# A change to a kernel

A Trainium2 kernel in raw Bass. Each change is traced through the code before it is run; then its result is given, and at the end why.

## The inputs

From the reference program:

~~~python
D_MODEL = 1024
BATCH = 1
SEQ = 512
DEPTH = 2
N_MIXERS = 2
CONV_CHANNELS = D_MODEL
CONV_WIDTH = 31
HEAD_DIM = 64
HEADS_PER_GROUP = 4
DILATION_PAIRS = ((128, 1), (512, 4), (2048, 16))
N_GROUPS = len(DILATION_PAIRS)
N_HEADS = N_GROUPS * HEADS_PER_GROUP
D_ATTN = N_HEADS * HEAD_DIM
N_BUCKETS = 32
REL_MAX_DISTANCE = 2048
D_FF = -(-8 * D_MODEL // (3 * 256)) * 256
EPS = 1e-6
N_CONV_LAYERS = (DEPTH + 1) // 2
N_ATTN_LAYERS = DEPTH // 2
NEG_INF = -1e30
DEPTH_2 = 1
RET_HEADS = 8
DSA_HEADS = 8
RET_WIDTH = RET_HEADS * HEAD_DIM
DSA_WIDTH = DSA_HEADS * HEAD_DIM
MIX_WIDTH = RET_WIDTH + DSA_WIDTH
IDX_HEADS = 8
IDX_DIM = 64
TOPK_MAX = 256
RET_CHUNK = 128
Q_BLOCK = 128
D_FF_2 = 2816
CONV_WIDTH_2 = 3
ROPE_THETA = 10000.0
IN_SIZES = (RET_WIDTH, RET_WIDTH, RET_WIDTH, RET_WIDTH,
            DSA_WIDTH, HEAD_DIM, HEAD_DIM,
            IDX_HEADS * IDX_DIM, IDX_DIM, IDX_HEADS)
_drawn_inputs = setup_inputs
def setup_inputs(seed=0):
    out = dict(first_inputs(seed))
    for name, value in second_inputs(seed + 1).items():
        if name != "x":
            out[name + "_2"] = value
    return out
def setup_inputs(seed=0):
    import zlib
    import numpy as np
    out = dict(_drawn_inputs(seed))
    spreads = {}
    factors = {'conv_b_pw1': 2.685,
     'conv_ln_b': 3.103,
     'mix_norm_post_2': 3.507,
     'ffn_norm_pre_2': 3.483,
     'ffn_norm_post_2': 5.084,
     'conv_b_2': 7.058}
    for name, (base, spread) in spreads.items():
        noise = np.random.default_rng([zlib.crc32(name.encode()), seed]).standard_normal(out[name].shape)
        drawn = base * np.exp(spread * noise) if base else spread * noise
        out[name] = __import__('jax').numpy.asarray(drawn.astype(out[name].dtype))
    for name, factor in factors.items():
        out[name] = (out[name] * factor).astype(out[name].dtype)
    return out
~~~

## The kernel

This version passes the check below. Parts that the changes do not touch are left out, as marked.

~~~python
import concourse.bass as bass
from concourse import mybir
from concourse.alu_op_type import AluOpType as ALU
from contextlib import ExitStack
F32 = mybir.dt.float32
F32R = mybir.dt.float32r
ACT = mybir.ActivationFunctionType
AX = mybir.AxisListType
P = 128
SEQ = 512
D_MODEL = 1024
DT = D_MODEL // P
CONV_WIDTH = 31
FF_TILES = 22
FF_HALF = FF_TILES // 2
EPS = 1e-6
COLS = 256
UNIT_K = FF_HALF
FIRST_COLS = DT // 2 * COLS
LAYERS = [("pw1", 8, 8), ("pw2", 4, 8),
          ("gu0a", 11, 8), ("dn0a", 4, 11), ("gu0b", 11, 8), ("dn0b", 4, 11),
          ("qkv", 9, 8), ("wo", 4, 6),
# ... lines 23 to 29 stand in the diff
RET_HEADS = 8
VECS = [("norm_mix0", 8), ("norm_mix1", 8), ("norm_ffn0", 8), ("norm_ffn1", 8), ("final", 8),
        ("b_pw1", 16), ("w_dw", CONV_WIDTH * 8), ("b_dw", 8), ("ln_g", 8), ("ln_b", 8), ("b_pw2", 8),
        ("mix_pre", 8), ("mix_post", 8), ("ffn_pre", 8), ("ffn_post", 8), ("conv3_w", 3 * 44), ("conv3_b", 44), ("masks", 8),
        ("ret_zeta", RET_HEADS), ("ret_carry", RET_HEADS // 2)]
MIX0, FFN0, MIX1, FFN1, FINAL, MIX_POST, FFN_PRE, FFN_POST = range(8)
X_BASE = {FFN0: 0, MIX1: 8, FFN1: 16, FINAL: 24, FFN_PRE: 40}
H_BASE = {MIX0: 0, FFN0: 8, MIX1: 16, FFN1: 24, FINAL: 32, FFN_PRE: 40}
Y_BASE = {MIX_POST: 0, FFN_POST: 8}
SS_ADDS = [4, 7, 7, 7, 7, 5, 7, 5]
POOL_LAST = 2
LN_PAIR = 4
LN_SUMS = [m for m in range(DT) if m != LN_PAIR + 1]
TOKEN_NORMS = [MIX0, MIX_POST, FFN_PRE, FFN_POST]
COPIED_NORMS = [FFN_PRE, FFN_POST]
SS_BASE = [sum(SS_ADDS[:n]) for n in range(8)]
HALF_TOKENS = SEQ // 2
HD = 64
GROUP_HEADS = 4
BUCKETS = 32
NEG = -1e30
DIAG = 384
TOPK = 128
PE_TILES = [(4, 0), (6, 10)]
PE_TAPS = [(m, t) for m, t0 in PE_TILES for t in range(t0, CONV_WIDTH)]
PE_ENDS = [n + 1 for n, (m, t) in enumerate(PE_TAPS) if t == CONV_WIDTH - 1]
DVE_TILES = [(0, 8, CONV_WIDTH), (2, 0, CONV_WIDTH), (3, 0, CONV_WIDTH), (6, 0, 10), (7, 0, CONV_WIDTH)]
DVE_TAPS = [12] * 7
POOL_TILES = [(0, 8), (1, CONV_WIDTH), (5, CONV_WIDTH)]
POOL_STEPS = [(m, t) for m, end in POOL_TILES for t in range(end + (end == CONV_WIDTH))]
POOL_ENDS = [len([x for x in POOL_STEPS if x[0] <= m]) for m, end in POOL_TILES]
SCALED = [n for n, (m, t) in enumerate(POOL_STEPS) if t >= (1 if m == 0 else 2) and t < CONV_WIDTH]
CHUNK, CHUNK_BUFS = 6, 4
CHUNKS = (len(PE_TAPS) + CHUNK - 1) // CHUNK
# ... lines 64 to 114 left out
        self.name, self.n, self.kt, self.base = name, n, kt, base
# ... lines 116 to 143 left out
def build(nc, a, out):
    layers, base = {}, 0
# ... lines 146 to 150 left out
    of_unit = [l for l in order for _ in range(l.n)]
    by_blocks = [layers[name].base + j for name in KINDS for j, kind in enumerate(KINDS[name]) if kind == "S"]
# ... lines 153 to 156 left out
    ctx = ExitStack()
    with ctx:
# ... lines 159 to 200 left out
        T_g = sb("T_g", [P, SEQ])
        T_u = sb("T_u", [P, SEQ])
# ... lines 203 to 213 left out
        E_hi = [sb(f"E_hi{k}", [P, 4, QUARTER], F32R, at=e_at[k]) for k in range(4)]
        E_lo = [sb(f"E_lo{k}", [P, 4, QUARTER], F32R, at=e_at[k] + 4096) for k in range(4)]
        EZ = [sb(f"EZ{k}", [P, 4, QUARTER], at=e_at[k] + 4096) for k in range(4)]
# ... lines 217 to 255 left out
        ISC = sb("ISC", [P, 3, SEQ], at=arena + 59392)
        LEFT = sb("LEFT", [P, 3, SEQ], at=arena + 59392)
        SSUM2 = sb("SSUM2", [P, SEQ], at=arena + 61440)
        SQ2 = sb("SQ2", [P, 2, SEQ], at=arena + 63488)
        WK = sb("WK", [P, SEQ], at=arena + 65536)
        AV = sb("AV", [P, 4, HD], at=arena + 67584)
        LEFT0 = sb("LEFT0", [P, P], at=arena + 68608)
        IW = sb("IW", [P, 4, 8], at=arena + 69632)
        TOP8 = sb("TOP8", [P, 8], at=arena + 69760)
        NEGMAX = sb("NEGMAX", [P, 2, 2], at=arena + 69824)
        DEN = sb("DEN", [P, 2, 2], at=arena + 69856)
        RDEN = sb("RDEN", [P, 2, 2], at=arena + 69888)
        A2 = [sb(f"A2{i}", [P, SEQ], at=tail(i)) for i in range(2)]
        RF = sb("RF", [P, SEQ], at=tail(4))
        XI = sb("XI", [P, RET_HEADS // 2, P], at=xi_at)
        KT = sb("KT", [P, 3, P], at=xi_at + 2048)
        STATE = sb("STATE", [P, 3, HD], at=tail(0) + 2048)
        QX = [sb(f"QX{i}", [P, 3, P], at=tail(5) + 1536 * i) for i in range(2)]
        TS = [sb(f"TS{i}", [P, SEQ], at=tail(2 + i)) for i in range(2)]
        TAP = [SQ[:, 0, :], SQ[:, 1, :], STD[:], T_hid[:], T_u[:], R[:]]
        TAP += [sb(f"TAP{i}", [P, SEQ], at=arena + 32256 + 2048 * i)[:] for i in range(5)]
        CV2 = sb("CV2", [P, SEQ], at=arena + 32256 + 2048 * 5)
        GATE = [T_act, T_g]
        ZERO = sb("ZERO", [P, SEQ], at=arena + 26112)
        UP_hi = sb("UP_hi", [P, 2, PADDED], F32R, at=arena + 17408)
        UP_lo = sb("UP_lo", [P, 2, PADDED], F32R, at=arena + 21760)
        D_hi = [sb(f"D_hi{i}", [P, CHUNK, P], F32R, at=tail(i)) for i in range(3)]
        D_hi.append(sb("D_hi3", [P, CHUNK, P], F32R, at=arena + 26112))
        D_lo = [sb(f"D_lo{i}", [P, CHUNK, P], F32R, at=tail(3 + i)) for i in range(3)]
        D_lo.append(sb("D_lo3", [P, CHUNK, P], F32R, at=arena + 26112 + 3072))
        tap_hi = sb("tap_hi", [P, CONV_WIDTH * DT], F32R, at=arena + 68352)
        tap_lo = sb("tap_lo", [P, CONV_WIDTH * DT], F32R, at=arena + 69344)
        T4 = [T_g, T_u, T_act, T_hid]
        LN_SQ = [SQ[:, 0, :], SQ[:, 1, :], T_u[:], T_act[:]]
# ... lines 290 to 296 stand in the diff
            if isinstance(j, At):
                return vecs[:, bass.ds(j.v(1, o), 1)]
            return vecs[:, o + j:o + j + 1]
        ident, ones, headsum, later = (cmat[:, i, :] for i in range(4))
        def behind(L, u):
            return int(u.parity != L.base % 2)
        def raw_block(b, s, n):
            return W_raw[b][:, 0:DT * COLS].rearrange("p (k s n c) -> p k s n c", s=2, n=2, c=P)[:, :, s, n, :]
        def raw_front(b):
            return W_raw[b][:, 0:DT * COLS].rearrange("p (k s n c) -> p s k n c", s=2, n=2, c=P)[:, :, :, 0, :]
        def front(w):
            return w[:, 0:2 * BLOCK].rearrange("p (s k c) -> p s k c", s=2, c=P)
# ... lines 309 to 316 stand in the diff
            return raw_in[u % 2], 16 * (u // 2) + 16
        def row_stat(kind, t, i, blk, n):
            h = 2 * (t % 2) + i
            if t < 2:
                return ST[:, 0, kind, :].rearrange("p (b h) -> p b h", h=4)[:, blk:blk + n, h:h + 1].rearrange("p b o -> p (b o)")
            return MD[:, t // 2 - 1, blk:blk + n, 4 * kind + h:4 * kind + h + 1].rearrange("p b o -> p (b o)")
        def part(q):
            return slice(q * HALF_TOKENS, (q + 1) * HALF_TOKENS)
        def tokens(ap, blk):
            return ap[:, blk * P:(blk + 1) * P]
        DILATION = (1, 4, 16)
        def permuted(ap, g):
            return ap.rearrange("p (r i) -> p i r", r=DILATION[g]) if g else ap
        def by_step(ap, g):
            return ap.rearrange("p (i r) -> p i r", r=DILATION[g]) if g else ap
        def unpermuted(ap, g):
            if g == 0:
                return ap
            if g == 1:
                return ap.rearrange("p (i b) -> p b i", b=4)
            return ap.rearrange("p (i r) -> p r i", r=16)
        def blocked(ap, g):
            if g == 0:
                return ap
            return ap.rearrange("p (b i) -> p b i", b=4 if g == 1 else 16)
        JOBS = dilated_jobs()
        def sem(name):
            return ctx.enter_context(nc.semaphore(name))
        x_in = [sem(f"x_in{i}") for i in range(4)]
        vec_in = sem("vec_in")
        const2_in = sem("const2_in")
        const_in = sem("const_in")
        eps_set = sem("eps_set")
        raw_in = [sem(f"raw_in{b}") for b in range(2)]
# ... lines 351 to 356 left out
        acc_free = sem("acc_free")
        glu_made = acc_free
# ... lines 359 to 385 left out
        xc_sq = sem("xc_sq")
# ... lines 387 to 393 left out
        x_half = sem("x_half")
# ... lines 395 to 485 left out
        u_lo = sem("u_lo")
        diag_made = sem("diag_made")
        conv_pe = sem("conv_pe")
# ... lines 489 to 496 left out
        gate_summed, SUMMED0 = xc_made, DT + 1
# ... lines 498 to 506 left out
        block = ctx.enter_context(nc.Block())
        gu_base = {f"gu{l}{h}": 22 * l + 11 * k for l in range(3) for k, h in enumerate("ab")}
        @block.sync
        def _(sp):
            def load(L, src, j):
                u = j.plus(L.base)
                b = u.parity
                if u.i is not None or u.c >= 2:
                    if u.i is None and u.c - 2 in by_blocks:
                        sp.wait_ge(slot_lo, SLOT0 + 3 * by_blocks.index(u.c - 2) + 3)
# ... lines 517 to 520 left out
            def swap_kv():
                for i, dst in enumerate((KK, II)):
                    sp.wait_ge(raw_made, i + 1)
                    for lo in (0, HD):
                        sp.dma_start(dst[lo:lo + HD, :], A2[i][0:HD, :]).then_inc(kv_in[i], 16)
                        for q in range(2):
                            sp.dma_start(TSK[lo + 32 * q:lo + 32 * q + 32, i, :],
# ... lines 528 to 549 left out
            for k, L in enumerate(order):
# ... lines 551 to 579 left out
                if L.name in KINDS:
# ... lines 581 to 594 left out
        def _(pe):
# ... lines 596 to 625 left out
            def unit(L, j, x_hi, x_lo, ready=None, between=None, beside_second=None):
                u = j.plus(L.base)
                pe.wait_ge(w_lo, u.v(1, 1))
                if u.i is not None or u.c >= 2:
                    pe.wait_ge(acc_free, u.v(1, -1))
# ... lines 631 to 680 left out
            def last_unit(L):
                u = L.base + L.n - 1
                pe.wait_ge(w_lo, u + 1)
                pe.wait_ge(acc_free, u - 1)
                for q in range(2):
                    if q:
                        pe.wait_ge(acc_free, u)
# ... lines 688 to 717 left out
            def bias_products():
# ... lines 719 to 721 left out
                pe.wait_ge(acc_free, layers["pw2"].base)
# ... lines 723 to 759 left out
            for j in range(1, L.n):
                pe.wait_ge(w_lo, j + 1)
                if j >= 2:
                    pe.wait_ge(acc_free, j - 1)
# ... lines 764 to 772 left out
            pe.wait_ge(acc_free, L.n)
# ... lines 774 to 794 left out
            def three_units(L):
                pe.wait_ge(w_lo, L.base + 2)
                pe.wait_ge(acc_free, L.base)
# ... lines 798 to 827 left out
            def block_product(L, b, i, k, first, last):
                dst = quarters(L, b)[(0, 1, 2, 0, 1, 0, 3)[i]]
# ... lines 830 to 837 left out
                else:
                    m, half = 2 * k + (i in (2, 4)), i == 4
                    cols = slice(QUARTER * half, QUARTER * half + QUARTER)
# ... lines 841 to 845 left out
            def block_unit(L, j, l):
                u = L.base + j
                b, s = u % 2, by_blocks.index(u)
                pe.wait_ge(w_lo, u + 1)
                pe.wait_ge(acc_free, u - 1)
# ... lines 851 to 866 left out
            def mixed(l, name, norm=None):
                L = layers[name]
                for j in range(L.n):
                    if kind(L, j) == "S":
# ... lines 871 to 875 left out
            def feed_forward(l, norm):
                if f"gu{l}a" in KINDS:
# ... lines 878 to 905 left out
            def dilated_scores(n):
# ... lines 907 to 910 left out
                for blk, c, w, keys in blks:
                    for i in range(2):
                        lo = HD * i
                        k = VQK[lo:lo + HD, 12 + t, :]
                        k = k[:, P * keys[0]:P * (keys[-1] + 1)] if t < 2 else tokens(k, blk)
                        last = nc.tensor.matmul(S_BANK[i][:, c:c + w], tokens(VQK[lo:lo + HD, 6 + t, :], blk), k,
# ... lines 917 to 931 left out
            def dilated_values(n):
# ... lines 933 to 938 left out
                for x, (blk, c, key) in enumerate(ch):
                    first = x == 0 or ch[x - 1][0] != blk
                    end = x + 1 == len(ch) or ch[x + 1][0] != blk
                    for i in range(2):
                        lo = HD * i
                        last = nc.tensor.matmul(PV_BANK[lo:lo + HD, blk * P:(blk + 1) * P], VT[:, t, key, lo:lo + HD],
# ... lines 945 to 981 left out
            for j in range(1, L.n):
                u = L.base + j
                pe.wait_ge(w_lo, u + 1)
                if j == 1:
                    pe.wait_ge(acc_free, u - 1)
# ... lines 987 to 1021 left out
            def index_scores(p):
# ... lines 1023 to 1029 left out
                for i in range(2):
                    lo, w = HD * i, P * (b + 1)
                    nc.tensor.matmul(AUX[(2 * p + i) % 4][:, 0:w], IQ[lo:lo + HD, t, b * P:(b + 1) * P],
                                     II[lo:lo + HD, 0:w], start=True, stop=True).then_inc(idx_ps, 1)
# ... lines 1034 to 1080 left out
            def ret_states(t):
                pe.wait_ge(ret_taken, RET_STEPS * t + 2)
                pe.wait_ge(rv_tok, 2 if t < 2 else 4)
                for b in range(3):
                    for i in range(2):
                        lo, c = HD * i, HD * (2 * t + i)
                        last = nc.tensor.matmul(RS_BANK[1][lo:lo + HD, HD * b:HD * (b + 1)], KT[:, b, lo:lo + HD],
                                                RVT[:, b, c:c + HD], start=True, stop=True)
                last.then_inc(ret_ps, 1)
            def ret_scores(t):
                pe.wait_ge(rope_made, (11, 12, 15, 16)[t])
                pe.wait_ge(ret_taken, RET_STEPS * t + 5)
                for b in range(4):
                    for i in range(2):
                        lo = HD * i
                        last = nc.tensor.matmul(tokens(RS_BANK[i], b), RQK[lo:lo + HD, 4 + t, P * b:P * (b + 1)],
                                                RQK[lo:lo + HD, t, P * b:P * (b + 1)], start=True, stop=True)
                        if b == 3:
                            last.then_inc(ret_ps, 1)
            def ret_values(t):
# ... lines 1101 to 1103 left out
                for b in range(4):
                    for i in range(2):
                        lo, c = HD * i, HD * (2 * t + i)
                        nc.tensor.matmul(RO_BANK[lo:lo + HD, P * b:P * (b + 1)], RVT[:, b, c:c + HD], tokens(A2[i], b),
                                         start=(b == 0), stop=False)
                pe.wait_ge(qx_made, t + 1)
                for b in range(1, 4):
                    for i in range(2):
                        lo = HD * i
                        last = nc.tensor.matmul(RO_BANK[lo:lo + HD, P * b:P * (b + 1)], STATE[lo:lo + HD, b - 1, :],
                                                QX[t % 2][lo:lo + HD, b - 1, :], start=False, stop=(b == 3))
# ... lines 1115 to 1165 left out
            for j in range(1, L.n):
                u = L.base + j
                pe.wait_ge(w_lo, u + 1)
                if j == 1:
                    pe.wait_ge(acc_free, u - 1)
# ... lines 1171 to 1174 left out
                        pe.wait_ge(inp_taken, 2 * (j - 1) + half + 1)
                    if (j, half) == (12, 1):
                        pe.wait_ge(a_e, 32)
                    for k in range(L.kt):
                        last = product(u % 2, L, half, k, H_hi, H_lo, INP_BANKS[j][half])
                        if k == L.kt - 1:
                            last.then_inc(acc_ready, 1)
                        beside(SLOTS * j + 8 * half + k)
            L = layers["wout"]
            pe.wait_ge(w_lo, L.base + 1)
            pe.wait_ge(inp_taken, 25)
            for k in (4, 5, 6, 7, 0, 1, 2, 3):
                if k < 4:
                    pe.wait_ge(m_lo_made, k + 1)
                else:
                    pe.wait_ge(a_lo_made, k - 3)
                for half in range(2):
                    last = product(L.base % 2, L, half, k, H_hi, H_lo, first=4, last=3)
                    if k == 3:
                        last.then_inc(acc_ready, 1)
            steps(pe, L.n, lambda j: None if j.i is None and j.c == 0 else unit(L, j, H_hi, H_lo), first=1)
            u = L.base + L.n - 1
            pe.wait_ge(acc_free, u)
            idle_products(PS[2 * ((u + 1) % 2)], 1)
            token_sum(MIX_POST)
            pe.wait_ge(r_made, MIX_POST + 1)
            token_spread(AUX[1], r_ps)
            idle_products(PS[2 * ((u + 1) % 2)], 3)
            feed_forward(2, FFN_PRE)
            last_unit(layers["dn2b"])
            last_sum(1)
            last_spread(1)
        def split_hi(act, L, j):
# ... lines 1208 to 1213 stand in the diff
            n = min(L.kt, DT) * COLS
            act.wait_ge(raw_in[b], u.half(16, 16))
            if u.i is not None or u.c >= 2:
                act.wait_ge(acc_ready, u.v(2, -2))
            i = nc.scalar.activation(W_hi[b][:, 0:n], W_raw[b][:, 0:n], ACT.Copy)
            if L.kt > DT:
                i = nc.scalar.activation(W_hi_tail[behind(L, u)][:], W_raw[b][:, n:n + TAIL], ACT.Copy)
            i.then_inc(w_hi, 1)
        def front_of(act, u):
            act.wait_ge(*raw_of(u))
            act.wait_ge(acc_ready, 2 * u - 2)
            nc.scalar.activation(front(W_hi[u % 2]), raw_front(u % 2), ACT.Copy).then_inc(front_hi, 1)
        def front_sums(act, u):
            b = u % 2
            act.wait_ge(sums_made, SUMS0 + 4 * by_blocks.index(u) + 2)
            nc.scalar.activation(W_hi[b][:, 2 * BLOCK:4 * BLOCK], W_sum[b][:, 2 * BLOCK:4 * BLOCK], ACT.Copy).then_inc(w_hi, 1)
        def slots_of(act, u):
            s, L = by_blocks.index(u), of_unit[u]
            act.wait_ge(acc_ready, max(2 * L.base, 2 * by_blocks[s - 1] + 2 if s else 0))
            for i in range(2):
                act.wait_ge(sums_made, SUMS0 + 4 * s + 3 + i)
                nc.scalar.activation(SLOT_hi[i][:], (SUM4[L.base % 2], SUM3)[i][:], ACT.Copy).then_inc(slot_hi, 1)
            nc.scalar.activation(blocked4(SLOT_hi[2][:]), raw_block(u % 2, 1, 1), ACT.Copy).then_inc(slot_hi, 1)
        @block.scalar
        def _(act):
            act.dma_start(X[:, 2:4, :], a["x"][:, 2:4, :]).then_inc(x_in[1], 16)
            act.dma_start(cmat[:, 0:2, :], a["cmat"][:, 0:2, :]).then_inc(const_in, 16)
            act.dma_start(X[:, 6:8, :], a["x"][:, 6:8, :]).then_inc(x_in[3], 16)
            act.wait_ge(eps_set, 2)
            warms = [0]
            def warm_table(function):
                if warms[0]:
                    act.wait_ge(warmed, warms[0])
# ... lines 1247 to 1295 left out
            for m in range(DT):
# ... lines 1297 to 1301 left out
                if m == 5:
                    hi_of(act, At(1), of_unit[1])
# ... lines 1304 to 1414 left out
            def last_hi(part):
                u = At(layers["wout"].base + layers["wout"].n + 1)
                n = of_unit[u.c].kt * COLS // 2
# ... lines 1418 to 1420 left out
                cols = slice(part * n, part * n + n)
# ... lines 1422 to 1441 left out
                        h_hi(norm, gain, At(m))
                        square(norm, At(m))
                    if j:
                        pair(j - 1, l)
                    even(norm, gain, j, l)
            def mixed_steps(name, l, norm=None):
                L, q0 = layers[name], gu_base[name]
                def silu(j):
                    act.wait_ge(gate_in, q0 + j + 1)
                    nc.scalar.activation(T_act[:], T_g[:], ACT.Silu).then_inc(gate_act, 1)
                def up_out(j):
                    u = L.base + j
                    act.wait_ge(acc_ready, 2 * u + 2)
                    nc.scalar.activation(T_u[:], PS[2 * (u % 2) + 1][:], ACT.Copy).then_inc(acc_free, 1)
                def weights(j, end=False):
                    if kind(L, j) == "P":
                        split_hi(act, L, At(j - 2))
                def take(j, i, dst):
                    u = L.base + j
                    s = by_blocks.index(u)
                    act.wait_ge(*((part_made, PART0 + 5 * s + (1, 2, 4)[i]) if i < 3 else (acc_ready, 2 * u + 1)))
                    nc.scalar.activation(dst, quarters(L, u % 2)[i == 1], ACT.Copy).then_inc(part_taken, 1)
                for j in range(L.n):
                    u = L.base + j
                    last, this, then = (kind(L, j + n) for n in (-1, 0, 1))
                    first = norm is not None and j == 0
                    second = norm is not None and j == 1
                    if first:
                        continue
                    if second:
                        std(norm)
                        weights(2)
                        silu(0)
# ... lines 1475 to 1481 stand in the diff
                    if this == "S":
                        act.wait_ge(gate_act, 8 + q0 + j)
                        take(j, 0, T_g[:, 0:QUARTER])
                    if j:
                        hid_hi(At(j - 1), q0)
                    if this == "S":
                        take(j, 1, T_u[:, QUARTER:SEQ])
                    if then == "S":
                        front_sums(act, u + 1)
                    elif j and not second:
                        weights(j + 1)
                    if this == "S":
                        take(j, 2, T_g[:, QUARTER:SEQ])
                        take(j, 3, T_u[:, 0:QUARTER])
                    silu(j)
                    if this == "P" and then == "S":
                        slots_of(act, u + 1)
                up_out(L.n - 1)
                weights(L.n + 1)
                hid_hi(At(L.n - 1), q0)
            pair_steps("pw2", FFN0, "norm_ffn0", 0)
            mixed_steps("gu0a", 0, FFN0)
            add_steps("dn0a")
            mixed_steps("gu0b", 0)
            add_steps("dn0b", MIX1, "norm_mix1")
            L = layers["qkv"]
            def load_bias():
                act.wait_ge(scr_out, 16)
                t = bias_scratch.tensor
                def diagonals(h, rows, n):
                    return bass.AP(t, h * DIAG + rows - 1, [[12 * DIAG - 1, rows], [DIAG, GROUP_HEADS], [1, n]])
                act.dma_start(B0[:], diagonals(0, P, 2 * P)).then_inc(bias_in, 16)
                act.dma_start(B1[:], diagonals(4, P, P)).then_inc(bias_in, 16)
                act.wait_ge(pads_set, 3)
                for r in range(4):
                    act.dma_start(B2[32 * r:32 * r + 32, :, 32 * r:32 * r + 32], diagonals(8, 32, 32)).then_inc(bias_in, 16)
            def take_values(t):
                act.wait_ge(v_t, t + 1)
# ... lines 1520 to 1567 left out
            mixed_steps("gu1a", 1, FFN1)
            add_steps("dn1a")
            mixed_steps("gu1b", 1)
# ... lines 1571 to 1631 left out
            def keys_by_token(t):
# ... lines 1633 to 1636 left out
                for i in range(2):
                    lo = HD * i
                    nc.scalar.activation(KT[:, :, lo:lo + HD], PS[5][:, 0:3 * P].rearrange("p (b n) -> p b n", b=3)[:, :, lo:lo + HD],
# ... lines 1640 to 1720 left out
            def conv_gate_steps(name, j0, norm=None):
                L, q0 = layers[name], gu_base[name]
                def step(j):
# ... lines 1724 to 1731 left out
                    for i, y in enumerate((T_g, T_u)):
# ... lines 1733 to 1736 left out
                    nc.scalar.activation(T_act[:], T_g[:], ACT.Silu).then_inc(gate_act, 1)
# ... lines 1738 to 1893 left out
                                        XI[:, t:t + 1, :].to_broadcast([P, 3, P]), ALU.mult).then_inc(qx_made, 1)
            for j in ROPE_UNITS[3:]:
                rope(j)
                if INP_KINDS[j] == "rq":
                    for t in ((0, 1), (2, 3))[j == 9]:
                        queries_carried(t)
            add_squares(MIX_POST)
            for m in range(DT):
                add_square(FFN_PRE, At(m))
            nc.gpsimd.memset(GP[:, :, 0:2], 0.0).then_inc(pads_set, 1)
            add_squares(FFN_POST)
            for q in range(2):
                pool.wait_ge(r_copied, COPIED_NORMS.index(FFN_POST) + 1 + q)
                for i in range(POOL_LAST):
                    m, n = DT - POOL_LAST + i, POOL_LAST * q + i
                    pool.wait_ge(act_scaled, len(SCALED) + n + 1)
                    nc.gpsimd.tensor_tensor(Y[:, m, part(q)], Y[:, m, part(q)], R[:, part(q)], ALU.mult).then_inc(pool_tap, 1)
                    pool.wait_ge(pool_tap, len(POOL_STEPS) + n + 1)
                    nc.gpsimd.tensor_tensor(X[:, m, part(q)], X[:, m, part(q)], Y[:, m, part(q)], ALU.add).then_inc(x_pool, 1)
        @block.vector
        def _(dve):
            def h_lo(n, gain, m):
                dve.wait_ge(h_hi_made, m.v(1, H_BASE[n] + 1))
                dst = H_lo[:, bass.ds(m.v(), 1), :].rearrange("p o n -> p (o n)")
                hi = H_hi[:, bass.ds(m.v(), 1), :].rearrange("p o n -> p (o n)").bitcast(F32)
                src = X[:, bass.ds(m.v(), 1), :].rearrange("p o n -> p (o n)")
                scale = vec(gain, m) if gain is not None else FG[:, bass.ds(m.v(), 1)]
                nc.vector.scalar_tensor_tensor(out=dst, in0=src, scalar=scale, in1=hi, op0=ALU.mult,
                                               op1=ALU.subtract).then_inc(h_lo_made, 1)
            def rms(n):
                dve.wait_ge(std_made, n + 1)
                nc.vector.reciprocal(R[:], STD[:]).then_inc(r_made, 1)
                dve.wait_ge(r_made, n + 1)
            def split_lo(L, j):
# ... lines 1928 to 1933 stand in the diff
                n = min(L.kt, DT) * COLS
                dve.wait_ge(w_hi, u.v(1, 1))
                i = nc.vector.tensor_tensor(W_lo[b][:, 0:n], W_raw[b][:, 0:n], W_hi[b][:, 0:n].bitcast(F32), ALU.subtract)
                if L.kt > DT:
                    t = behind(L, u)
                    i = nc.vector.tensor_tensor(W_lo_tail[t][:], W_raw[b][:, n:n + TAIL], W_hi_tail[t][:].bitcast(F32), ALU.subtract)
                i.then_inc(w_lo, 1)
            def first_sums(u):
                b, n = u % 2, 4 * by_blocks.index(u)
                dve.wait_ge(*raw_of(u))
                dve.wait_ge(acc_ready, 2 * u - 2)
                one, two = (blocked4(W_sum[b][:, BLOCK * i:BLOCK * (i + 1)]) for i in (2, 3))
                nc.vector.tensor_tensor(one, raw_block(b, 0, 1), raw_block(b, 1, 1), ALU.add).then_inc(sums_made, 1)
                dve.wait_ge(sums_made, SUMS0 + n + 1)
                nc.vector.tensor_tensor(two, one, raw_block(b, 0, 0), ALU.subtract).then_inc(sums_made, 1)
            def other_sums(u):
                b, n = u % 2, 4 * by_blocks.index(u)
                two = blocked4(W_sum[b][:, 3 * BLOCK:4 * BLOCK])
                dve.wait_ge(sums_made, SUMS0 + n + 2)
                nc.vector.tensor_tensor(blocked4(SUM4[of_unit[u].base % 2][:]), raw_block(b, 1, 0), two, ALU.subtract).then_inc(sums_made, 1)
                nc.vector.tensor_tensor(blocked4(SUM3[:]), raw_block(b, 0, 0), raw_block(b, 0, 1), ALU.subtract).then_inc(sums_made, 1)
            def front_of(u):
                b = u % 2
                dve.wait_ge(front_hi, FRONT0 + by_blocks.index(u) + 1)
                nc.vector.tensor_tensor(front(W_lo[b]), raw_front(b), front(W_hi[b]).bitcast(F32), ALU.subtract)
            def front_sums(u):
                b = u % 2
                dve.wait_ge(w_hi, u + 1)
                dve.wait_ge(sums_made, SUMS0 + 4 * by_blocks.index(u) + 3)
                nc.vector.tensor_tensor(W_lo[b][:, 2 * BLOCK:4 * BLOCK], W_sum[b][:, 2 * BLOCK:4 * BLOCK],
                                        W_hi[b][:, 2 * BLOCK:4 * BLOCK].bitcast(F32), ALU.subtract).then_inc(w_lo, 1)
            def slots_of(u):
                b, s = u % 2, by_blocks.index(u)
                for i in range(2):
                    dve.wait_ge(slot_hi, SLOT_HI0 + 3 * s + i + 1)
                    nc.vector.tensor_tensor(SLOT_lo[i][:], (SUM4[of_unit[u].base % 2], SUM3)[i][:], SLOT_hi[i][:].bitcast(F32),
                                            ALU.subtract).then_inc(slot_lo, 1)
                dve.wait_ge(slot_hi, SLOT_HI0 + 3 * s + 3)
                nc.vector.tensor_tensor(blocked4(SLOT_lo[2][:]), raw_block(b, 1, 1), blocked4(SLOT_hi[2][:]).bitcast(F32),
                                        ALU.subtract).then_inc(slot_lo, 1)
# ... lines 1974 to 2002 left out
            lo_of(At(1), of_unit[1])
# ... lines 2004 to 2065 left out
            nc.vector.reciprocal(T_g[:], STD[:]).then_inc(ln_r, 1)
            dve.wait_ge(ln_r, 1)
            def ln_scale(m):
                nc.vector.tensor_tensor(CV[:, m, :], CV[:, m, :], T_g[:], ALU.mult).then_inc(ln_scaled, 1)
# ... lines 2070 to 2078 left out
            def add_steps(name, x0, norm=None, gain=None, bias=None):
                L = layers[name]
                def step(j):
                    u = j.plus(L.base)
                    b = u.parity
                    for half in range(2):
# ... lines 2085 to 2087 left out
                        if name in scaled:
                            n = 8 * scaled.index(name) + m.c
                            t = (T_g, T_u)[half]
# ... lines 2091 to 2098 left out
                        i.then_inc(x_ready, 1) if x0 is not None else i.then_inc(x_half, 1)
                    if x0 is not None:
                        dve.wait_ge(x_ready, j.v(2, x0 + 2))
                    else:
                        dve.wait_ge(x_half, j.v(2, (0 if name == "dn0a" else 8) + 2))
                    nc.vector.sem_inc(acc_free, 1)
# ... lines 2105 to 2109 left out
            def differences(norm, gain, p, l):
                n = 4 * (4 * l + p)
                one, two = slice(0, QUARTER), slice(QUARTER, SEQ)
                z, x, scale, e = ZB[p % 2], X[:, 2 * p + 1, :], vec(gain, 2 * p + 1), EZ[p]
                dve.wait_ge(z_made, Z0 + 4 * l + p + 1)
                nc.vector.tensor_tensor(e[:, 0, :], z[:, two], z[:, one], ALU.subtract).then_inc(diff_made, 1)
                nc.vector.scalar_tensor_tensor(out=e[:, 2, :], in0=x[:, two], scalar=scale, in1=z[:, two], op0=ALU.mult,
                                               op1=ALU.subtract).then_inc(diff_made, 1)
                dve.wait_ge(diff_made, DIFF0 + n + 1)
                nc.vector.scalar_tensor_tensor(out=e[:, 1, :], in0=x[:, two], scalar=scale, in1=e[:, 0, :], op0=ALU.mult,
                                               op1=ALU.subtract).then_inc(diff_made, 1)
                dve.wait_ge(diff_made, DIFF0 + n + 3)
                nc.vector.scalar_tensor_tensor(out=e[:, 3, :], in0=x[:, one], scalar=scale, in1=e[:, 1, :], op0=ALU.mult,
                                               op1=ALU.subtract).then_inc(diff_made, 1)
            def pair(p, l):
                dve.wait_ge(pair_hi, PAIR_HI0 + 4 * l + p + 1)
                nc.vector.tensor_tensor(E_lo[p][:], EZ[p][:], E_hi[p][:].bitcast(F32), ALU.subtract).then_inc(pair_lo, 1)
            def pair_steps(name, x0, norm, gain, l, bias=None):
                L = layers[name]
                for j in range(L.n):
                    u = L.base + j
                    if j:
                        differences(norm, gain, j - 1, l)
                    for half in range(2):
                        m = 2 * j + half
                        dve.wait_ge(acc_ready, 2 * u + half + 1)
                        x = X[:, m, :]
                        if bias is None:
                            i = nc.vector.tensor_tensor(x, x, PS[2 * (u % 2) + half][:], ALU.add)
                        else:
                            i = nc.vector.scalar_tensor_tensor(out=x, in0=PS[2 * (u % 2) + half][:], scalar=vec(bias, At(m)),
                                                               in1=x, op0=ALU.add, op1=ALU.add)
                        i.then_inc(x_ready, 1)
                    dve.wait_ge(x_ready, x0 + 2 * j + 2)
                    nc.vector.sem_inc(acc_free, 1)
                    for half in range(2):
                        h_lo(norm, gain, At(2 * j + half))
                    split_lo(L, At(j))
                    if j:
# ... lines 2149 to 2176 stand in the diff
                    nc.vector.tensor_tensor(T_hid[:], T_u[:], T_act[:], ALU.mult).then_inc(hid_made, 1)
                def hid_lo(j):
                    dve.wait_ge(hid_hi_made, q0 + j + 1)
                    nc.vector.tensor_tensor(HID_lo[:, j, :], T_hid[:], HID_hi[:, j, :].bitcast(F32),
                                            ALU.subtract).then_inc(hid_lo_made, 1)
                    dve.wait_ge(hid_lo_made, q0 + j + 1)
                def weights(j):
                    if kind(L, j) == "P":
                        split_lo(L, At(j - 2))
                for j in range(L.n):
                    u = L.base + j
                    last, this, then = (kind(L, j + n) for n in (-1, 0, 1))
                    second = norm is not None and j == 1
                    if norm is not None and j == 0:
                        continue
                    if second:
                        rms(norm)
                        gate(0)
                        differences(norm, gain, 3, l)
# ... lines 2196 to 2205 stand in the diff
                        hid_lo(j - 1)
                    if then == "S":
                        front_of(u + 1)
                        other_sums(u + 1)
                        front_sums(u + 1)
                    elif j and not second:
                        weights(j + 1)
                    if second:
                        pair(3, l)
                    gate(j)
                    if this == "P" and then == "S":
                        slots_of(u + 1)
                hid(L.n - 1)
                weights(L.n + 1)
                hid_lo(L.n - 1)
            def hidden(L, j, q0, lo=True):
                dve.wait_ge(gate_act, j.v(1, 8 + q0 + 1))
                nc.vector.tensor_tensor(T_hid[:], T_u[:], T_act[:], ALU.mult).then_inc(hid_made, 1)
                if lo:
                    split_lo(L, j)
                dve.wait_ge(hid_hi_made, j.v(1, q0 + 1))
                k = bass.ds(j.v(), 1)
                hi = HID_hi[:, k, :].rearrange("p o n -> p (o n)").bitcast(F32)
                nc.vector.tensor_tensor(HID_lo[:, k, :].rearrange("p o n -> p (o n)"), T_hid[:], hi,
                                        ALU.subtract).then_inc(hid_lo_made, 1)
                dve.wait_ge(hid_lo_made, j.v(1, q0 + 1))
            pair_steps("pw2", 0, FFN0, "norm_ffn0", 0, bias="b_pw2")
            mixed_steps("gu0a", 0, FFN0, "norm_ffn0")
            add_steps("dn0a", None)
            mixed_steps("gu0b", 0)
            add_steps("dn0b", 8, MIX1, "norm_mix1")
            L = layers["qkv"]
            def taken_qkv(j, half):
                kind, g = QKV_UNITS[j]
# ... lines 2240 to 2243 left out
                if half:
                    dve.wait_ge(qkv_made, 2 * j + 2)
                    nc.vector.sem_inc(acc_free, 1)
# ... lines 2247 to 2363 left out
            mixed_steps("gu1a", 1, FFN1, "norm_ffn1")
            add_steps("dn1a", None)
            mixed_steps("gu1b", 1)
# ... lines 2367 to 2369 left out
            def taken(j, half):
# ... lines 2371 to 2390 left out
                if half:
                    dve.wait_ge(inp_taken, 2 * j + 2)
                    nc.vector.sem_inc(acc_free, 1)
# ... lines 2394 to 2538 left out
            def y_steps(name, y0, add):
                L = layers[name]
                def step(j):
                    u = j.plus(L.base)
                    for half in range(2):
# ... lines 2544 to 2551 left out
                        i.then_inc(x_half, 1) if y0 is None else i.then_inc(y_ready, 1)
                    if y0 is None:
                        dve.wait_ge(x_half, j.v(2, 16 + 2))
                    else:
                        dve.wait_ge(y_ready, j.v(2, y0 + 2))
                    nc.vector.sem_inc(acc_free, 1)
# ... lines 2558 to 2571 left out
            def last_lo(part):
                u = At(layers["wout"].base + layers["wout"].n + 1)
                n = of_unit[u.c].kt * COLS // 2
                dve.wait_ge((w_half, w_hi)[part], (2, u.c + 1)[part])
                cols = slice(part * n, part * n + n)
# ... lines 2577 to 2602 left out
            def conv_gate_steps(name, j0, norm=None):
                L, q0 = layers[name], gu_base[name]
                q = q0 - 44
                def step(j):
# ... lines 2607 to 2621 left out
                    nc.vector.sem_inc(acc_free, 1)
                    for i, y in enumerate((T_g, T_u)):
# ... lines 2624 to 2626 left out
                    for i, y in enumerate((T_g, T_u)):
# ... lines 2628 to 2761 left out
~~~

## The check

Each version is built for the chip and then run in the instruction-level simulator with its race detector on. The run must end, and the outputs must be finite and agree with the reference within bounds. A version can fail by a data race, a semaphore race, a deadlock, NaN or inf, wrong values, a read of memory that it has not written, or a refusal by the build. The simulator fills memory that was never written with NaN and refuses most reads of bytes that still belong to an earlier tile. The race detector takes semaphore waits and drains, with what follows from them, as order. Queue order serves between TensorE's matmuls and transposes, except in the row-tile case below; on another engine it does not order a compute instruction's write after an earlier compute instruction's read, whatever the distance. It also counts as data races, when nothing orders them, two engines on one PSUM bank and 32-partition quadrant, reads included; two matmuls from different row tiles of one tiling mode into one bank and quadrant; and two Pool instructions in which different Q7 cores both read or both write the same 16 partitions, the cores being counted from each operand's start partition. A wait on an engine's compute instruction covers its earlier compute instructions. Most reads of SBUF or PSUM bytes last written under another tensor's name are refused, padding included.

## Change 1, to the kernel above

~~~diff
--- before.py
+++ after.py
@@ -23,7 +23,7 @@
           ("gu1a", 11, 8), ("dn1a", 4, 11), ("gu1b", 11, 8), ("dn1b", 4, 11),
           ("inp", 13, 8), ("wout", 4, 8),
           ("gu2a", 11, 8), ("dn2a", 4, 11), ("gu2b", 11, 8), ("dn2b", 4, 11)]
-KINDS = {"gu0a": "PPPSSSPSSSP", "gu0b": "PPSSSPSSSSP", "gu1a": "PPPSSSPSSSP", "gu1b": "PPSSSPSSSSP"}
+KINDS = {"gu0a": "PPPSSSSSSSP", "gu0b": "SSSSSSSSSSP", "gu1a": "PPPSSSSSSSP", "gu1b": "SSSSSSSSSSP"}
 QUARTER = SEQ // 2
 BLOCK = 4 * P
 PARTS = 7
@@ -290,7 +290,8 @@
         FIRST_SQ = [SSUM[:], SQ[:, 0, :], SQ[:, 1, :], T_g[:], T_u[:], T_act[:], T_hid[:], R[:]]
         bias_scratch = nc.dram_tensor("bias_scratch", (P, 12, DIAG), F32, kind="Internal").ap()
         bias_rows = nc.dram_tensor("bias_rows", (12, DIAG), F32, kind="Internal").ap()
-        PS = [ctx.enter_context(nc.psum_tensor(f"PS{i}", [P, SEQ], F32)) for i in range(8)]
+        PSUM = ctx.enter_context(nc.psum_tensor("PSUM", [P, 8, SEQ], F32))
+        PS = [PSUM[:, i, :] for i in range(8)]
         AUX = PS[4:8]
         def vec(name, j, n=1):
             o = vec_at[name]
@@ -309,8 +310,12 @@
         def blocked4(ap):
             return ap.rearrange("p (k c) -> p k c", c=P)
         def quarters(L, b):
-            a = PS[6:8] if b == L.base % 2 else (PS[5], PS[4])
-            return [x[:, 0:QUARTER] for x in (PS[2 * b], PS[2 * b + 1], a[0], a[1])]
+            x, y = (6, 7) if b == L.base % 2 else (4, 5)
+            return [PSUM[:, i, 0:QUARTER] for i in (y, x, 2 * b, 2 * b + 1)]
+        def two_quarters(L, b, i):
+            lo = 2 * b + i
+            hi = (6 if b == L.base % 2 else 4) + i
+            return PSUM[:, lo:hi + 1:hi - lo, 0:QUARTER]
         def kind(L, j):
             return KINDS[L.name][j] if 0 <= j < L.n else "P"
         def raw_of(u):
@@ -1208,6 +1213,11 @@
             u = j.plus(L.base + 2)
             if u.i is None and u.c >= units:
                 return
+            if u.i is None and u.c in by_blocks:
+                if u.c == of_unit[u.c].base:
+                    front_of(act, u.c)
+                    front_sums(act, u.c)
+                return
             hi_of(act, u, L if u.i is not None else of_unit[u.c])
         def hi_of(act, u, L):
             b = u.parity
@@ -1475,7 +1485,7 @@
                         pair(3, l)
                     if j and last == "P":
                         up_out(j - 1)
-                    if this == "S" and last == "S":
+                    if this == "S" and (last == "S" or j == 0):
                         slots_of(act, u)
                     if then == "S":
                         front_of(act, u + 1)
@@ -1928,6 +1938,13 @@
                 u = j.plus(L.base + 2)
                 if u.i is None and u.c >= units:
                     return
+                if u.i is None and u.c in by_blocks:
+                    if u.c == of_unit[u.c].base:
+                        first_sums(u.c)
+                        front_of(u.c)
+                        other_sums(u.c)
+                        front_sums(u.c)
+                    return
                 lo_of(u, L if u.i is not None else of_unit[u.c])
             def lo_of(u, L):
                 b = u.parity
@@ -2149,28 +2166,26 @@
                         pair(j - 1, l)
             def mixed_steps(name, l, norm=None, gain=None):
                 L, q0 = layers[name], gu_base[name]
-                one, two = slice(0, QUARTER), slice(QUARTER, SEQ)
+                def halves(t):
+                    return t[:].rearrange("p (h n) -> p h n", h=2)
                 def gate(j):
                     u = L.base + j
                     if kind(L, j) == "P":
                         dve.wait_ge(acc_ready, 2 * u + 1)
                         nc.vector.tensor_tensor(T_g[:], PS[2 * (u % 2)][:], R[:], ALU.mult).then_inc(gate_in, 1)
                         return
-                    s, q = by_blocks.index(u), quarters(L, u % 2)
+                    s = by_blocks.index(u)
                     dve.wait_ge(part_made, PART0 + 5 * s + 5)
                     dve.wait_ge(part_taken, TAKEN0 + 4 * s + 3)
-                    nc.vector.tensor_tensor(T_g[:, one], T_g[:, one], q[2], ALU.add).then_inc(gate_summed, 1)
-                    nc.vector.tensor_tensor(T_g[:, two], T_g[:, two], q[1], ALU.add).then_inc(gate_summed, 1)
-                    dve.wait_ge(gate_summed, SUMMED0 + 3 * s + 2)
+                    nc.vector.tensor_tensor(halves(T_g), halves(T_g), two_quarters(L, u % 2, 0), ALU.add).then_inc(gate_summed, 1)
+                    dve.wait_ge(gate_summed, SUMMED0 + s + 1)
                     nc.vector.tensor_tensor(T_g[:], T_g[:], R[:], ALU.mult).then_inc(gate_in, 1)
                 def up(j):
                     u = L.base + j
-                    s, q = by_blocks.index(u), quarters(L, u % 2)
+                    s = by_blocks.index(u)
                     dve.wait_ge(part_taken, TAKEN0 + 4 * s + 4)
-                    nc.vector.tensor_tensor(T_u[:, two], T_u[:, two], q[0], ALU.add).then_inc(gate_summed, 1)
                     dve.wait_ge(acc_ready, 2 * u + 2)
-                    dve.wait_ge(gate_summed, SUMMED0 + 3 * s + 3)
-                    nc.vector.tensor_tensor(T_u[:, one], T_u[:, one], q[3], ALU.add).then_inc(acc_free, 1)
+                    nc.vector.tensor_tensor(halves(T_u), halves(T_u), two_quarters(L, u % 2, 1), ALU.add).then_inc(acc_free, 1)
                 def hid(j):
                     dve.wait_ge(gate_act, 8 + q0 + j + 1)
                     dve.wait_ge(acc_free, L.base + j + 1)
@@ -2196,10 +2211,10 @@
                         weights(2)
                     if last == "S":
                         up(j - 1)
-                        if this == "S":
-                            slots_of(u)
                     if j:
                         hid(j - 1)
+                    if this == "S" and (last == "S" or j == 0):
+                        slots_of(u)
                     if then == "S":
                         first_sums(u + 1)
                     if j:
~~~

### Trace

1. The diff, hunk by hunk.
 - `KINDS`: units change from "P" to "S". gu0a and gu1a have j = 3..9 as "S". gu0b and gu1b have j = 0..9 as "S", so a layer now starts with "S".
 - `PS`: eight PSUM tensors become slices of one `PSUM` [P, 8, SEQ].
 - `quarters`: banks renumbered; new `two_quarters` gives a two-bank operand.
 - ACT `split_hi`: skips block units, except a layer's first, where `front_of` and `front_sums` run.
 - ACT `mixed_steps`: `slots_of` also at j == 0.
 - DVE `split_lo`: the matching branch, with `first_sums`, `front_of`, `other_sums`, `front_sums`.
 - DVE `gate`/`up`: pairs of adds merged; `gate_summed` goes from 3 to 1 per block unit.
 - DVE `mixed_steps`: `slots_of` moves behind `hid`, and also runs at j == 0.

2. Unit numbers. The layer sizes give pw1 0, pw2 8, gu0a 12, dn0a 23, gu0b 27, dn0b 38. `by_blocks` begins 15..21, then 27..36. Unit 27 is gu0b j = 0 with s = 7, parity 1, equal to base % 2.

3. Do the new banks still carry the right quarters? For unit 27, `quarters` gives [PS7, PS6, PS2, PS3]. The gate formerly added q[2] to `one` and q[1] to `two`, so PS2 then PS6. `two_quarters(L, 1, 0)` has lo = 2, hi = 6, and slice 2:7:4 is banks 2, 6. In `up`, i = 1 gives 3:8:4, banks 3 and 7, which are q[3] and q[0], the former order. For unit 28, b = 0, it gives 0:5:4 and 1:6:4. The smallest step, 2 (banks 2 and 4 or 3 and 5), also yields two entries. The mapping closes.

4. Is the operand legal? Each add has one PSUM input, fp32, the other being SBUF `halves(...)` of shape [P, 2, 256]. The Trainium skill's PSUM page limits VectorE to one PSUM tensor input, and the advanced page says trn2 may read several banks in one instruction. The partition comes from dim 0 alone, and the step between banks is 512 elements per bank, within 16 bits. It closes. One PSUM tensor of 16 KiB per partition is the same total as eight banks.

5. Do merged adds meet a bank in use? `gate` waits `PART0 + 5 * s + 5` and `TAKEN0 + 4 * s + 3`. It reads q1 and q2, whose final products are indices 4 and 2 in `(0, 1, 2, 0, 1, 0, 3)`. ACT's fourth take reads q0 and PE's last product writes q3, different banks. `up` waits part_taken +4 and `acc_ready, 2 * u + 2`, so q0 and q3 are both complete and ACT has left q0. Hidden lines hold the exact increments of part_made; the printed waits agree with this.

6. Counts of `gate_summed`. One increment per block unit; unit 15 waits SUMMED0 + 1, unit 27 SUMMED0 + 8, matching s + 1. The removed increment in `up` loses only the wait beside it. `hid` still waits `acc_free, L.base + j + 1`, which the merged add raises. Closed.

7. Weight flow for unit 27. dn0a step j = 2 calls `split_lo` with u = 23 + 2 + 2 = 27, a layer base, so sums, fronts and one w_lo increment are produced there; ACT does one w_hi. Step j = 3 has u = 28, in `by_blocks` but not a base, so both return, and gu0b's j = 0 produces unit 28 through `then == "S"`. Each unit is counted once. ACT `front_sums` waits for two sums and DVE makes them before its wait on `front_hi`, so no cycle appears. `slots_of` at j = 0 runs on both engines; ACT waits `max(2 * L.base, ...)` = 54, which PE reaches after unit 26.

8. Of PE's work `first_sums(27)` waits only `acc_ready` 52, and `other_sums` then writes `SUM4[1]` and `SUM3` while unit 26 may still be multiplying. Whether those share bytes with the dn layers' tails stands in left-out lines, so this stays open. ACT's slot wait on 2 * L.base suggests the slots, at least, do share storage with something earlier.

9. Who used T_g and T_u before gu0b's first takes? In dn0a's DVE `add_steps`, `if name in scaled:` takes `t = (T_g, T_u)[half]` as a temporary. The contents of `scaled` and lines 2091 to 2098 are left out. Is dn0a in it? `h_lo` builds H from `X` times the gain only, with no R. `gate` multiplies T_g by R, while the up product goes to T_u without R, and `hid` multiplies T_u by T_act. The missing factor R must then be applied on the linear down output, and the printed T_g/T_u branch in `add_steps` is the place that fits. GpSimd cannot read PSUM and an ACTIVATE takes only per-partition scales, so DVE does that product. DVE therefore writes and reads T_g, T_u in dn0a's step 3 for unit 26.

10. What orders ACT's first takes behind that? ACT at gu0b j = 0 runs: `slots_of(act, 27)`, `front_of(act, 28)`, the wait `gate_act, 8 + q0 + 0`, then `take(0, 0, T_g[:, 0:QUARTER])`, then `take(0, 1, T_u[:, QUARTER:SEQ])`.
 - `slots_of` waits acc_ready 54 (PE) and sums_made, made by DVE in step 2, before step 3.
 - `front_of(act, 28)` waits raw_in and acc_ready 2 * 28 - 2 = 54, neither raised by DVE.
 - `gate_act` is ACT's own count from silu.
 - `take` waits part_made of unit 27, raised by PE.

11. Could PE carry the order? `block_unit` for unit 27 waits w_lo 28, reached in DVE step 2, and `acc_free, u - 1` = 26. dn0a's units 23..26 raise acc_free to 24..27 at the end of steps 0..3, so 26 is step 2's. Step 3's increment is not demanded. Waits at 851 to 866 are left out. A slot_lo wait before the first product would order it, since DVE's `slots_of(27)` follows step 3. But in the S-to-S pattern the front weights are readied a unit early and the slots late, so the first products use the front. The first ACT wait on DVE work after step 3 is `front_sums(act, 28)`, through `first_sums(28)`, and it stands after both takes.

12. Was this ordered before? With j = 0 as "P", DVE itself wrote T_g in `gate(0)`, and ACT's `up_out(0)` came in j = 1 after `silu(0)`, which waits `gate_in, q0 + 1`, raised by DVE behind step 3. The new j = 0 takes precede `silu(0)`, so that chain no longer covers them. The same pattern recurs at gu1b after dn1a.

13. Weighing. Banks, quarters, counts and weight production close. The fault met first is ACT writing T_g[0:256] and T_u[256:512] for unit 27 while DVE's step 3 of dn0a still writes or reads them, with no semaphore chain between. A race detector that takes waits as order would flag it whatever the timing. The remaining doubt is the contents of `scaled` and hidden PE waits. A possible overlap of the early sums with dn0a's weights would be reported as the same class. The forecast is a data race at the entry to gu0b.

Verdict before the run: it fails with a data race (chance of passing: 21 in 100).

### Result

The version failed with a data race.

~~~text
RaceCondition: Single-core race (core 0)
WRITE(T_g_81) without proper synchronization with prior op READ(T_g_81) which is DVE instruction #382, but this WRITE is only synchronized with DVE instructions through #380.
Prior Instruction I-14223 : DVE TensorTensor wait:S[u_lo]>=9 out=[dt.float32@X_49_set+3072:[[4096, 128], [1, 512]]] in=[dt.float32@X_49_set+3072:[[4096, 128], [1, 512]], dt.float32@T_g_81_set:[[512, 128], [1, 512]]] op=AluOpType.add  update:S[x_half]++1
Current Instruction I-10737 : ACT Activation wait:S[conv_pe]>=88 out=[dt.float32@T_g_81_set:[[512, 128], [1, 256]]] in=[dt.float32@PSUM_set+3584:[[4096, 128], [1, 256]], 0, 1, 0] func=ActivationFunctionType.Copy  update:S[xc_sq]++1
~~~

## Trying a fix

Steps 9 to 12 found it: DVE #382 is the add of `T_g` into `X` raising `x_half`; ACT's take of unit 27 overwrites `T_g` with DVE covered only through #380. A wait on `acc_free` for `L.base` supplies dn0a's last step, and serves `T_u` and gu1b too.

~~~diff
--- before.py
+++ after.py
@@ -1492,4 +1492,6 @@
                     if this == "S":
                         act.wait_ge(gate_act, 8 + q0 + j)
+                        if j == 0:
+                            act.wait_ge(acc_free, L.base)
                         take(j, 0, T_g[:, 0:QUARTER])
                     if j:
~~~

DVE raises `acc_free` to 27 only after waiting for both `x_half` increments of dn0a's last step, so both takes of unit 27 follow its uses of `T_g` and `T_u`. The next increment comes from `up(0)`, which needs these takes, so the count is safe. No cycle shows: that step needs only unit 26. A second fault in left-out PE waits or the storage of the early sums remains possible. Chance of passing: 72 in 100.

The patched version passed the check.

The run confirms that `acc_free` at `L.base` orders the takes behind dn0a's last step; the patched version was not run on a chip. The patch cures the fault. It gives up only the overlap of these takes with that step, and keeps the change. The same guarded line serves gu1b; no run removed it there alone, so its need there is not proven. The forecast's doubt about left-out PE waits and the early sums' storage did not show.

## Why change 1 failed

The deciding rule is the check's: on different engines, a write after a read needs a path of semaphore waits. The Trainium skill's architecture page calls unsynchronised access by independent engines a real hazard; a late DVE would add wrong residuals on a chip (not run).

Before the change j = 0 was "P". DVE itself wrote `T_g` in `gate(0)`, behind its own wait on `x_half` that closes step 3 of `add_steps`, and ACT's writes followed `gate_in`.

The trace in hindsight. Steps 9 to 12 decided it and hold for `T_g`. Step 9 inferred the contents of `scaled` from the missing factor R, and step 11 rested on unseen PE waits; the result confirms both for `T_g`. Step 7's call of `split_lo` in dn0a is also in left-out lines. Step 8's doubt about `SUM4` and `SUM3` was not raised by the message, and the patched version leaves those waits alone and passes. The `T_u` and gu1b cases were not reported; the new wait covers them too.

To carry over. When a layer's first unit changes kind so that another engine becomes the first writer of a shared temporary, list the last reads and writes of that temporary in the preceding layer and find the chain of semaphore waits that orders them before the new write.
